# A change to a kernel

A Trainium2 kernel in Tile. Each change is traced through the code before it is run; then its result is given, and at the end why.

## The inputs

From the reference program:

~~~python
D_MODEL = 1024
BATCH = 1
SEQ = 256
DEPTH = 2
N_A = (DEPTH + 1) // 2
N_B = DEPTH // 2
HEAD_DIM = 64
A_GROUPS = 3
A_HEADS_PER_GROUP = 5
A_HEADS = A_GROUPS * A_HEADS_PER_GROUP
A_WIDTH = A_HEADS * HEAD_DIM
DILATED_PATTERNS = ((128, 1), (512, 4), (2048, 16))
QUERY_BLOCK = 128
ROT_DIM = HEAD_DIM // 4
ROPE_THETA = 500000.0
NEG_INF = -1e30
CHUNK = 128
GMLP_HALF = 2 * D_MODEL
GMLP_GROUPS = 8
N_EXPERT_GROUPS = 4
EXPERTS_PER_GROUP = 4
N_EXPERTS = N_EXPERT_GROUPS * EXPERTS_PER_GROUP
TOP_K_INNER = 2
D_EXPERT = 256
EPS = 1e-6
kernel_name = "hybrid_dilated_attn_gmlp_hmoe_encoder"
_drawn_inputs = setup_inputs
def setup_inputs(seed: int = 0) -> dict:
    key = jax.random.key(seed)
    ks = jax.random.split(key, 24)
    f32 = jnp.float32
    def nrm(k, shape, fan_in, s=1.0):
        return jax.random.normal(k, shape, f32) * (s * fan_in ** -0.5)
    def gain(k, shape):
        return 1.0 + 0.02 * jax.random.normal(k, shape, f32)
    D = D_MODEL
    return {
        "x": jax.random.normal(ks[0], (BATCH, SEQ, D), f32),
        "c": jax.random.normal(ks[1], (BATCH, D), f32),
        "norm_mix": gain(ks[2], (DEPTH, D)),
        "norm_ffn": gain(ks[3], (DEPTH, D)),
        "w_ada": nrm(ks[4], (DEPTH, D, 6 * D), D, 0.5),
        "b_ada": 0.01 * jax.random.normal(ks[5], (DEPTH, 6 * D), f32),
        "a_w_qkv": nrm(ks[6], (N_A, D, 3 * A_WIDTH), D),
        "a_w_o": nrm(ks[7], (N_A, A_WIDTH, D), A_WIDTH),
        "b_w_in": nrm(ks[8], (N_B, D, 2 * GMLP_HALF), D),
        "b_v_gain": gain(ks[9], (N_B, GMLP_HALF)),
        "b_w_s": nrm(ks[10], (N_B, GMLP_GROUPS, CHUNK, CHUNK), CHUNK),
        "b_b_s": 1.0 + 0.01 * jax.random.normal(ks[11], (N_B, GMLP_GROUPS, CHUNK), f32),
        "b_w_o": nrm(ks[12], (N_B, GMLP_HALF, D), GMLP_HALF),
        "r_w_group": nrm(ks[13], (DEPTH, D, N_EXPERT_GROUPS), D),
        "r_b_group": 0.01 * jax.random.normal(ks[14], (DEPTH, N_EXPERT_GROUPS), f32),
        "r_w_expert": nrm(ks[15], (DEPTH, N_EXPERT_GROUPS, D, EXPERTS_PER_GROUP), D),
        "r_b_expert": 0.01 * jax.random.normal(ks[16], (DEPTH, N_EXPERT_GROUPS, EXPERTS_PER_GROUP), f32),
        "e_w_gate": nrm(ks[17], (DEPTH, N_EXPERTS, D, D_EXPERT), D),
        "e_w_up": nrm(ks[18], (DEPTH, N_EXPERTS, D, D_EXPERT), D),
        "e_w_down": nrm(ks[19], (DEPTH, N_EXPERTS, D_EXPERT, D), D_EXPERT),
        "final_norm": gain(ks[20], (D,)),
    }
def setup_inputs(seed=0):
    import zlib
    import numpy as np
    out = dict(_drawn_inputs(seed))
    spreads = {}
    factors = {'norm_mix': 4.728,
     'norm_ffn': 3.771,
     'b_ada': 2.864,
     'b_v_gain': 8.0,
     'b_b_s': 8.0,
     'r_b_group': 5.013,
     'r_b_expert': 8.0,
     'final_norm': 2.951}
    for name, (base, spread) in spreads.items():
        noise = np.random.default_rng([zlib.crc32(name.encode()), seed]).standard_normal(out[name].shape)
        drawn = base * np.exp(spread * noise) if base else spread * noise
        out[name] = __import__('jax').numpy.asarray(drawn.astype(out[name].dtype))
    for name, factor in factors.items():
        out[name] = (out[name] * factor).astype(out[name].dtype)
    return out
~~~

## The kernel

This version passes the check below. Parts that the changes do not touch are left out, as marked.

~~~python
from contextlib import ExitStack
import concourse.bass as bass
import concourse.tile as tile
from concourse import mybir
from concourse._compat import with_exitstack
F32 = mybir.dt.float32
F32R = mybir.dt.float32r
BF16 = mybir.dt.bfloat16
I32 = mybir.dt.int32
U32 = mybir.dt.uint32
AF = mybir.ActivationFunctionType
OP = mybir.AluOpType
AX = mybir.AxisListType
PSUM = bass.MemoryType.PSUM
P = 128
D = 1024
T = 256
DC = D // P
NB = T // P
NH = 15
HD = 64
NE = 16
CAP = 32
SL = 2 * CAP
NEG = -1e30
EPS = 1e-6
W8, W4, K1 = 18, 8, 8
W2 = 8
F_Y = (4, 0, 0, 0)
RG = 0
I_LN = 1
W3 = 2
QA = 1
A_B = ((3, 0, 0, 0), (0, 0, 0, 0))
A_C = (1, 4, 6)
LB = 0
A_G = (1, 2, 1, 1, 1)
A_J = (1, 2, 3, 4, 5, 6, 7)
A_V, A_S, A_O = (3, 4, 6, 7), (0, 1, 1, 1, 1, 1, 1, 1, 1, 1, 1, 1, 1), (0, 0, 0, 1, 1, 1, 1, 1)
A_E = ((0, 0, 0, 0, 0, 0, 0, 0), (0, 0, 0, 0, 0, 0, 0, 0))
ON_PE = (tuple(range(12, 24)), tuple(range(0, 8)))
C_ID, C_IOTA, C_I16, C_G16, C_COS, C_SIN, C_FOLD, C_N = 0, 128, 160, 176, 192, 208, 224, 256
K_B, K_NORM, K_VG, K_C, K_S, K_N = 0, 96, 128, 144, 152, 160
@with_exitstack
def encoder(ctx: ExitStack, tc: tile.TileContext, a: dict, out: bass.AP, dbg=None):
    nc = tc.nc
    ctx.enter_context(tc.manual_schedule())
    const = ctx.enter_context(tc.tile_pool(name="const", bufs=1))
    w8 = ctx.enter_context(tc.tile_pool(name="w8", bufs=W8))
    w4 = ctx.enter_context(tc.tile_pool(name="w4", bufs=W4))
    k1 = ctx.enter_context(tc.tile_pool(name="k1", bufs=K1))
    sm = ctx.enter_context(tc.tile_pool(name="sm", bufs=3))
    ps = ctx.enter_context(tc.tile_pool(name="ps", bufs=1, space=PSUM))
    def big(name, shape=(P, 2048), dt=F32):
        return w8.tile(list(shape), dt, name=name, tag="w8")
    def mid(name, shape=(P, D), dt=F32):
        return w4.tile(list(shape), dt, name=name, tag="w4")
    def small(name, shape=(P, T), dt=F32):
        return k1.tile(list(shape), dt, name=name, tag="k1")
    def warm(n):
        p = bank("warm")
        for _ in range(n):
            mm(p, zeros.to_broadcast([P, P]), zeros.to_broadcast([P, 512]), start=True, stop=True)
    def load(name, src, shape=(P, 2048)):
        t = big(name, shape)
        nc.sync.dma_start(t, src)
        return t
    def bank(name, shape=(P, 512)):
        return ps.tile(list(shape), F32, name=name, tag="b", bufs=4)
    def bank2(name, shape=(P, 1024)):
        return ps.tile(list(shape), F32, name=name, tag="s", bufs=2)
    mm = nc.tensor.matmul
    V, S, G = nc.vector, nc.scalar, nc.gpsimd
    def rows(src, n):
        return bass.AP(tensor=src.tensor, offset=src.offset, ap=[[0, P], [1, n]])
    X = [const.tile([P, D], F32, name=f"X{b}") for b in range(NB)]
    cact = const.tile([P, D], F32, name="cact")
    cz = const.tile([P, DC, 37], F32, name="cz")
    G.memset(cz, 0.0)
    cst = const.tile([P, C_N], F32, name="cst")
    cols = const.tile([P, K_N], F32, name="cols")
    nc.sync.dma_start(cols, a["cols"])
    nc.sync.dma_start(cst, a["cst"][:, 0:C_N])
    trif = small("trif", (P, P))
    nc.sync.dma_start(trif, a["cst"][:, C_N:C_N + P])
    for b in range(NB):
        nc.sync.dma_start(X[b], a["x"][b * P:(b + 1) * P, :])
    rb = const.tile([P, 48], F32, name="rb")
    ident = cst[:, C_ID:C_ID + P]
    iota = cst[:, C_IOTA:C_IOTA + CAP]
    junk = const.tile([P, 512], BF16, name="junk")
    nhalf = const.tile([P, 1], F32, name="nhalf")
    G.memset(nhalf, -0.5)
    tri = const.tile([P, P], BF16, name="tri")
    G.tensor_copy(tri, trif)
    ones = const.tile([P, 1], BF16, name="ones")
    G.memset(ones, 1.0)
    zeros = const.tile([P, 1], BF16, name="zeros")
    G.memset(zeros, 0.0)
    sg = [const.tile([P, NB, 2, SL], F32, name=f"sg{i}") for i in range(2)]
    for t in sg:
        G.memset(t, 0.0)
    sx = const.tile([P, NB, 2, SL], F32R, name="sx")
    G.memset(sx.bitcast(F32), 0.0)
    modc = [const.tile([P, 48], F32, name=f"modc{l}") for l in range(2)]
    GS = {}
    FN, fin = [], []
    ada_next = [0]
    gt = {}
    def ada_cols(l, i):
        if i < 8:
            return (i, 8 + i)
        if i < 12:
            return (16 + 2 * (i - 8), 17 + 2 * (i - 8))
        if i < 20:
            return (24 + i - 12, 32 + i - 12)
        return (40 + 2 * (i - 20), 41 + 2 * (i - 20))
    def gains(l, f, j0, j1):
        if (l, f) not in GS:
            GS[l, f] = (const.tile([P, DC], F32, name=f"G{l}{f}"), const.tile([P, DC], F32, name=f"B{l}{f}"))
        g, b = GS[l, f]
        sh, sc = (24, 32) if f else (0, 8)
        kb = K_B + 48 * l
        kn = K_NORM + 16 * l + 8 * f
        for j in [slice(j0, j1)]:
            o = lambda base: slice(base + j0, base + j1)
            V.tensor_tensor(g[:, j], modc[l][:, o(sc)], cols[:, o(kb + sc)], op=OP.add)
            V.scalar_tensor_tensor(g[:, j], g[:, j], 1.0, cols[:, o(kn)], op0=OP.add, op1=OP.mult)
            V.tensor_tensor(b[:, j], modc[l][:, o(sh)], cols[:, o(kb + sh)], op=OP.add)
    def row_gate(l, f):
        ada_upto(24 * l + (24 if f else 12))
        c0 = 40 if f else 16
        col = sm.tile([P, DC], F32, name="gcol")
        V.tensor_tensor(col, modc[l][:, c0:c0 + 8], cols[:, K_B + 48 * l + c0:K_B + 48 * l + c0 + 8], op=OP.add)
        g = mid("gt")
        row_of(g, col)
        gt[l, f] = g
    def row_of(out, col):
        for h in range(2):
            p = bank("pgt", (P, 4, P))
            for j in range(4):
                nc.tensor.transpose(p[:, j, :], col[:, 4 * h + j:4 * h + j + 1].to_broadcast([P, P]), ident)
            S.activation(out[:, h * 512:(h + 1) * 512], p.rearrange("p a b -> p (a b)"), AF.Copy)
    ada_wait = []
    def ada_load(n):
        for _ in range(n):
            l, i = divmod(ada_next[0], 24)
            ada_next[0] += 1
            ada_wait.append((l, i, load("wada", a["w_ada"][l, i])))
    def ada(n, ahead=0):
        for _ in range(n):
            if not ada_wait:
                ada_load(1)
            l, i, w = ada_wait.pop(0)
            if i in ON_PE[l]:
                ada_mm(l, i, w)
            else:
                ada_tile(l, i, w)
                if i == 19:
                    gains(l, 1, 0, 8)
        if ahead > len(ada_wait):
            ada_load(ahead - len(ada_wait))
    acc, rows_done = {}, []
    def ada_mm(l, i, w):
        i0, i1 = ON_PE[l][0], ON_PE[l][-1]
        if i == i0:
            acc[l] = bank("pada")
        e = 5 - (i - i0) // 2
        for q in range(4):
            k = 4 * (i % 2) + q
            mm(acc[l][q * 32:(q + 1) * 32, :], cz[:, k, e:e + 32], w[:, q * 512:(q + 1) * 512], start=(i == i0),
               stop=(i == i1), skip_group_check=True)
        if i == i1:
            t = mid("arow", (P, 512))
            S.activation(t, acc[l], AF.Copy)
            rows_done.append((l, i0 // 2, (i1 + 1 - i0) // 2, t))
    def ada_close():
        while rows_done:
            l, r0, n, t = rows_done.pop(0)
            p = bank("pcol", (P, 4, n))
            for q in range(4):
                mm(p[:, q, :], t[:, q * P:(q + 1) * P], cst[:, C_FOLD:C_FOLD + n], start=True, stop=True)
            V.tensor_copy(modc[l][:, 4 * r0:4 * (r0 + n)].rearrange("p (r q) -> p q r", q=4), p)
            gains(l, 0 if r0 == 0 else 1, 0, 8)
    def ada_tile(l, i, w):
        for h, c in enumerate(ada_cols(l, i)):
            V.scalar_tensor_tensor(w[:, h * D:(h + 1) * D], w[:, h * D:(h + 1) * D], 1.0, cact, op0=OP.mult, op1=OP.mult,
                                   accum_out=modc[l][:, c:c + 1])
    def ada_upto(n):
        while ada_next[0] - len(ada_wait) < n:
            ada(1)
        ada_close()
    def square(src, n, ss):
        S.activation(junk, src[:, n * 512:(n + 1) * 512], AF.Square, scale=1.0 / 32.0,
                     accum_out=ss[:, n:n + 1])
    def rstd(ss):
        V.scalar_tensor_tensor(ss[:, 2:3], ss[:, 0:1], EPS, ss[:, 1:2], op0=OP.add, op1=OP.add)
        r = sm.tile([P, 1], F32, name="rstd")
        G.tensor_tensor(r, ss[:, 2:3], nhalf, op=OP.pow)
        return r
    def sums():
        return [sm.tile([P, 3], F32, name="ss") for b in range(NB)]
    def turn_x(xT, b, h, eng):
        p = bank("ptr", (P, 4, P))
        for j in range(4):
            nc.tensor.transpose(p[:, j, :], X[b][:, (4 * h + j) * P:(4 * h + j + 1) * P], ident)
        o = xT[:, 4 * h:4 * h + 4, b * P:(b + 1) * P]
        if eng is S:
            S.activation(o, p, AF.Copy)
        else:
            eng.tensor_copy(o, p)
    def turn_all(squares=True):
        xT = big("xT", (P, DC, T))
        for h in range(2):
            for b in range(NB):
                turn_x(xT, b, h, V if h == squares else S)
                if squares and h == 0:
                    square(X[b], 1, fin[b])
        return xT, [rstd(fin[b]) for b in range(NB)]
    def row_scale(rs):
        p = bank("prs", (P, T))
        for b in range(NB):
            nc.tensor.transpose(p[:, b * P:(b + 1) * P], rs[b].to_broadcast([P, P]), ident)
        r = small("rsr")
        V.tensor_copy(r, p)
        return r
    def natural(x):
        return x.rearrange("p (m r) -> p r m", r=2)
    def parity(x):
        return x.rearrange("p (r m) -> p r m", r=2)
    def modulate(l, j, xT, rsr, hx, w, n, done=None):
        g, bb = GS[l, 0]
        t = small("hj")
        if l:
            V.scalar_tensor_tensor(t, xT[:, j, :], g[:, j:j + 1], rsr, op0=OP.mult, op1=OP.mult)
        else:
            V.scalar_tensor_tensor(parity(t), natural(xT[:, j, :]), g[:, j:j + 1], natural(rsr), op0=OP.mult,
                                   op1=OP.mult)
        fresh = not done
        if fresh:
            done = mid("whi", dt=F32R), mid("wlo", dt=F32R)
            S.activation(done[0][:, :n], w, AF.Copy)
        S.activation(hx[0][:, j, :], t, AF.Identity, bias=bb[:, j:j + 1])
        V.scalar_tensor_tensor(hx[1][:, j, :], t, bb[:, j:j + 1], hx[0][:, j, :].bitcast(F32), op0=OP.add,
                               op1=OP.subtract)
        if fresh:
            V.tensor_tensor(done[1][:, :n], w, done[0][:, :n].bitcast(F32), op=OP.subtract)
        return [done]
    def split(w, n, m=P):
        hi, lo = mid("whi", dt=F32R), mid("wlo", dt=F32R)
        S.activation(hi[:m, :n], w, AF.Copy)
        V.tensor_tensor(lo[:m, :n], w, hi[:m, :n].bitcast(F32), op=OP.subtract)
        return hi, lo
    def residual(y, g, b, n):
        sl = slice(n * 512, (n + 1) * 512)
        t = mid("rt", (P, 512))
        V.tensor_tensor(t, y[:, sl], g[:, sl], op=OP.mult)
        V.tensor_tensor(X[b][:, sl], X[b][:, sl], t, op=OP.add)
        if (b, n) == (0, 0):
            fin[:] = sums()
        if n == 0:
            square(X[b], n, fin[b])
    RT = {}
    def router_load(l):
        RT[l] = small("wr", (P, DC, 32))
        nc.sync.dma_start(RT[l], a["w_r"][l])
    def router_prep(l):
        ada_upto(24 * l + 20)
        g, bb = GS[l, 1]
        wr = RT[l]
        wg = const.tile([P, DC, 32], F32, name="wg", tag="wg", bufs=1)
        V.tensor_tensor(wg, wr, g[:, :, None].to_broadcast([P, DC, 32]), op=OP.mult)
        p = bank("plb", (P, 24))
        for k in range(DC):
            mm(p, bb[:, k:k + 1].to_broadcast([P, P]), wr[:, k, 0:24], start=(k == 0), stop=(k == 7))
        lb = sm.tile([P, 24], F32, name="lb", bufs=1)
        V.tensor_tensor(lb, p, rb[:, 24 * l:24 * l + 24], op=OP.add)
        RT[l] = (wg, lb)
    def three(x, w):
        return ((x[0], w[0]), (x[1], w[0]), (x[0], w[1]))
    WTS = {}
    def weights(l, p, part):
        w = WTS.setdefault((l, p), {})
        if part not in w and p < 8:
            w[part] = True
            if part < 2:
                for e in range(2):
                    w[e, part] = load("wgu", a["e_gu"][l, 2 * p + e, part])
            else:
                for e in range(2):
                    w[2, e] = load("wdn", a["e_dn"][l, 2 * p + e], (P, 2, D))
    def attention():
        csil = sm.tile([P, DC], F32, name="csil", bufs=1)
# ... lines 294 to 312 left out
        def acc(b, n):
            return pq[b, n][:, :480] if n < 2 else pk[b][:, (n - 2) * 512:(n - 2) * 512 + 480]
        def project(o, j, w):
            for b in range(NB):
                for i, (x_, w_) in enumerate(three(hx, w)):
                    for n in range(2):
                        mm(o(b, n), x_[:, j, b * P:(b + 1) * P], w_[:, n * 480:(n + 1) * 480],
                           start=(j == 0 and i == 0), stop=(j == 7 and i == 2))
        for j in range(DC):
            if j:
                wa[j] = load("wada", a["w_ada"][0, j])
            w = load("wqk", a["w_qk"][j], (P, 1920))
            if j:
                ada_tile(0, j, wa[j])
            gains(0, 0, j, j + 1)
            ws = modulate(0, j, xT, rsr, hx, w[:, 0:960], 960)
            ws.append(split(w[:, 960:1920], 960))
            for u in range(2):
                project(lambda b, n: acc(b, 2 * u + n), j, ws[u])
        ada_next[0] = DC
        wv = {0: load("wv", a["w_v"][0], (P, 2, 960))}
        vs = {0: split(wv[0][:, 0, :], 960)}
        QK = [big("QK", (P, 30, HD)) for b in range(NB)]
# ... lines 336 to 344 left out
        VV = big("VV", (P, NB, 960))
        QT = [big("QT", (P, 8, T)) for _ in range(2)]
        def rope(b):
            r1, r2 = QK[b][:, :, 0:8], QK[b][:, :, 8:16]
            cos = cst[:, None, C_COS + 8 * b:C_COS + 8 * b + 8].to_broadcast([P, 30, 8])
            sin = cst[:, None, C_SIN + 8 * b:C_SIN + 8 * b + 8].to_broadcast([P, 30, 8])
            t = mid("rope", (P, 4, 30, 8))
            V.tensor_tensor(t[:, 0], r1, cos, op=OP.mult)
            V.tensor_tensor(t[:, 1], r2, sin, op=OP.mult)
            V.tensor_tensor(t[:, 2], r2, cos, op=OP.mult)
            V.tensor_tensor(t[:, 3], r1, sin, op=OP.mult)
            V.tensor_tensor(r1, t[:, 0], t[:, 1], op=OP.subtract)
            V.tensor_tensor(r2, t[:, 2], t[:, 3], op=OP.add)
        def turn_qk(b, u):
            p = bank2("pT", (P, 8, P))
            for c in range(8):
                w = P if c < 7 else HD
                src = QK[b].rearrange("p h d -> p (h d)")[:, u * 960 + c * P:u * 960 + c * P + w]
                nc.tensor.transpose(p[:w, c, :], src, ident)
            sl = slice(b * P, (b + 1) * P)
            S.activation(QT[u][:, 0:7, sl], p[:, 0:7, :], AF.Copy)
            V.tensor_copy(QT[u][:HD, 7, sl], p[:HD, 7, :])
        pav, PT, prob, tot = {}, {}, {}, {}
        mask = []
        def score(s):
            h, qb = divmod(s, 2)
            p = bank2("pS")
            own = slice(qb * P, (qb + 1) * P)
            for g, (c0, keys) in enumerate(((128, slice(0, T)), (512, own), (384, own))):
                i = 3 * h + g
                r = slice((i % 2) * HD, (i % 2) * HD + HD)
                mm(p[:, c0:c0 + keys.stop - keys.start], QT[0][r, i // 2, own], QT[1][r, i // 2, keys],
                   start=True, stop=True)
            return p
        def soften(s, p):
            e = mid("prob", (P, 512))
            mn = sm.tile([P, 1], F32, name="mn")
            V.tensor_tensor_reduce(e, p[:, 128:640], mask[0][:, s % 2, :], -0.125, -NEG, OP.add, OP.min, mn)
            tot[s] = sm.tile([P, 1], F32, name="tot")
            S.activation(e, e, AF.Exp, bias=mn, scale=-1.0, accum_out=tot[s])
            prob[s] = e
        def normalise(s):
            ri = sm.tile([P, 1], F32, name="ri")
            V.reciprocal(ri, tot.pop(s))
            V.tensor_scalar_mul(prob[s], prob[s], ri)
        def turn(s):
            h, qb = divmod(s, 2)
            if qb == 0:
                PT[h] = PT[h - 1] if h % 2 else big("PT", (P, 2, 4, T))
            e = prob.pop(s)
            p = bank("pP", (P, 4, P))
            for c in range(4):
                nc.tensor.transpose(p[:, c, :], e[:, c * P:(c + 1) * P], ident)
            S.activation(PT[h][:, h % 2, :, qb * P:(qb + 1) * P], p, AF.Copy)
        def values(h):
            for g in range(3):
                i = 3 * h + g
                c = i // 2
                if i % 2 == 0:
                    pav[c] = bank("pav", (P, T))
                r = slice((i % 2) * HD, (i % 2) * HD + HD)
                for kb in range(NB):
                    v = VV[:, kb, i * HD:(i + 1) * HD]
                    if g == 0:
                        mm(pav[c][r, :], v, PT[h][:, h % 2, kb, :], start=(kb == 0), stop=(kb == NB - 1),
                           skip_group_check=True)
                    else:
                        own = slice(kb * P, (kb + 1) * P)
                        mm(pav[c][r, own], v, PT[h][:, h % 2, 4 - g, own], start=(kb == 0), stop=True,
                           skip_group_check=True)
                if i % 2 == 1 or i == NH - 1:
                    w = P if i % 2 else HD
                    S.activation(natural(ox[0][:w, c, :]), parity(pav[c][:w, :]), AF.Copy)
                    V.tensor_tensor(natural(ox[1][:w, c, :]), parity(pav[c][:w, :]),
                                    natural(ox[0][:w, c, :].bitcast(F32)), op=OP.subtract)
        for j in range(DC):
            if j + 1 < DC:
                if (j + 1) % 2 == 0:
                    wv[j + 1] = load("wv", a["w_v"][(j + 1) // 2], (P, 2, 960))
                if j == 5:
                    mask.append(load("mask", a["mask"], (P, NB, 512)))
                vs[j + 1] = split(wv[(j + 1) // 2 * 2][:, (j + 1) % 2, :], 960)
            else:
                soften(0, score(0))
            project(lambda b, n: pv[b, n][:, :480], j, vs.pop(j))
            if j < 2:
                rope(j)
            elif 3 <= j < 7:
                turn_qk((j - 3) % 2, (j - 3) // 2)
            if j in A_V:
                ada(1)
            if j == 7:
                ada(0, 3)
        router_load(0)
        nc.sync.dma_start(rb, rows(a["rb"], 48))
        for b in range(NB):
            for n in range(2):
                o = VV[:, b, n * 480:(n + 1) * 480]
                if n:
                    V.tensor_copy(o, pv[b, n][:, :480])
                else:
                    S.activation(o, pv[b, n][:, :480], AF.Copy)
        ox = (big("ohi", (P, 8, T), F32R), big("olo", (P, 8, T), F32R))
        wo = {}
        def load_wo(i):
            if i < 3:
                wo[i] = load("wo", a["w_o"][2 * i * P:(2 * i + 2) * P, :].rearrange("(k p) d -> p k d", p=P), (P, 2, D))
            else:
                wo[i] = big("wo", (P, 2, D))
                nc.sync.dma_start(wo[i][:, 0, :], a["w_o"][6 * P:7 * P, :])
                nc.sync.dma_start(wo[i][:HD, 1, :], a["w_o"][7 * P:7 * P + HD, :])
        def split_wo(c):
            m = P if c < 7 else HD
            return split(wo[c // 2][:m, c % 2, :], D, m)
        y, ws = [], {}
        def project_out(c):
            m = P if c < 7 else HD
            for d in (c, c + 1, c + 2):
                if d < 8 and d not in ws:
                    if d % 2 == 0 and d // 2 not in wo:
                        load_wo(d // 2)
                    ws[d] = split_wo(d)
            if c < 6:
                for b in range(NB):
                    proj_out(y, b, ox, ws[c], c, m, c == 0, False)
        for s in range(1, 13):
            if s < 10:
                p = score(s)
            if A_S[s]:
                ada(1, 3)
            if 2 <= s < 12:
                turn(s - 2)
            if 1 <= s < 11:
                normalise(s - 1)
            if s < 10:
                soften(s, p)
            if s >= 4 and s % 2 == 0:
                values((s - 4) // 2)
            if s in (6, 8):
                load_wo(s // 2 - 3)
            if s == 8:
                ws[0] = split_wo(0)
            if s >= 10:
                if s == 10:
                    y += [bank2("y") for b in range(NB)]
                project_out(s - 10)
        for c in range(3, 8):
            project_out(c)
            ada(A_O[c], 3 if c < 7 else 0)
            if c == 3:
                ada_close()
            if c == 4:
                row_gate(0, 0)
                weights(0, 0, 0)
                weights(0, 0, 1)
            if c == 6:
                router_prep(0)
                weights(0, 0, 2)
            if c == 7:
                ada_load(3 - len(ada_wait))
                weights(0, 1, 0)
                weights(0, 1, 1)
                ada_load(LB)
        for n in range(2):
            for b in range(NB):
                for c in (6, 7):
                    proj_out(y, b, ox, ws[c], c, P if c < 7 else HD, False, c == 7, (n,))
                residual(y[b], gt[0, 0], b, n)
    def proj_out(y, b, x, w, c, m, first, last, ns=(0, 1)):
        for i, (x_, w_) in enumerate(three(x, w)):
            for n in ns:
                mm(y[b][:, n * 512:(n + 1) * 512], x_[:m, c, b * P:(b + 1) * P], w_[:m, n * 512:(n + 1) * 512],
                   start=(first and i == 0), stop=(last and i == 2))
    IN, INS = {}, {}
    def in_load(j):
        if j not in IN:
            IN[j] = load("win", a["w_in"][j])
    def in_split(j, u):
        if (j, u) not in INS:
            INS[j, u] = split(IN[j][:, u * D:(u + 1) * D], D)
        return INS[j, u]
    def gating():
        xT, rs = turn_all(False)
        rsr = row_scale(rs)
        warm(W2)
        hx = (big("hhi", (P, DC, T), F32R), big("hlo", (P, DC, T), F32R))
        pq = {(b, n): bank("pq") for b in range(NB) for n in range(2)}
        pk = [bank2("pk") for b in range(NB)]
        def acc(b, n):
            return pq[b, n] if n < 2 else pk[b][:, (n - 2) * 512:(n - 1) * 512]
        win, ws = {}, {}
        def fetch_load(t):
            if t < 8 and t not in win:
                win[t] = load("win", a["w_in"][8 + t])
        def fetch(i):
            if i < 16:
                t = i // 2
                fetch_load(t)
                ws[i] = split(win[t][:, (i % 2) * D:(i % 2 + 1) * D], D)
        wo, wos = {}, {}
        def fetch_o(c):
            if c < 16:
                if c % 2 == 0:
                    wo[c // 2] = load("bwo", a["b_wo"][c // 2], (P, 2, D))
                wos[c] = split(wo[c // 2][:, c % 2, :], D)
        for j in range(DC):
            if j + 1 < DC:
                in_load(j + 1)
            if j == 6:
                fetch_load(0)
            if j == 7:
                fetch_load(1)
            if j in A_J:
                ada(1)
            wj = modulate(1, j, xT, rsr, hx, IN[j][:, 0:D], D, INS.get((j, 0)))
            wj.append(in_split(j, 1))
            for u in range(2):
                for b in range(NB):
                    for i, (x_, w_) in enumerate(three(hx, wj[u])):
                        for n in range(2):
                            mm(acc(b, 2 * u + n), x_[:, j, b * P:(b + 1) * P], w_[:, n * 512:(n + 1) * 512],
                               start=(j == 0 and i == 0), stop=(j == 7 and i == 2))
        vv = [big("vv") for b in range(NB)]
        gx = ([big("ghi", (P, 8, T), F32R) for _ in range(2)], [big("glo", (P, 8, T), F32R) for _ in range(2)])
        st = [sm.tile([P, 4, 6], F32, name="bst") for b in range(NB)]
        fetch(0)
        fetch(1)
        for n in range(4):
            for b in range(NB):
                S.activation(vv[b][:, n * 512:(n + 1) * 512], acc(b, n), AF.Gelu)
                V.bn_stats(st[b][:, n, :], vv[b][:, n * 512:(n + 1) * 512])
        def layer_norm():
            mv = [sm.tile([P, 2], F32, name="bmv") for b in range(NB)]
            r = [sm.tile([P, 2], F32, name="lrs") for b in range(NB)]
            for b in range(NB):
                V.bn_aggr(mv[b], st[b].rearrange("p a b -> p (a b)"))
                V.tensor_scalar_add(r[b][:, 0:1], mv[b][:, 1:2], EPS)
                G.tensor_tensor(r[b][:, 1:2], r[b][:, 0:1], nhalf, op=OP.pow)
            for b in range(NB):
                V.tensor_scalar(vv[b], vv[b], mv[b][:, 0:1], r[b][:, 1:2], op0=OP.subtract, op1=OP.mult)
        ada(A_G[0])
        wb = big("wb", (P, 2, 8, P))
        wsb, bsb = wb[:, 0], wb[:, 1]
        nc.sync.dma_start(wsb, a["w_s"])
        row_of(bsb.rearrange("p a b -> p (a b)"), cols[:, K_S:K_S + 8])
        uT = {}
        held = []
        def gate_split():
            while held:
                c, tf = held.pop(0)
                hi = gx[0][c // 8][:, c % 8, :]
                S.activation(hi, tf, AF.Copy)
                V.tensor_tensor(gx[1][c // 8][:, c % 8, :], tf, hi.bitcast(F32), op=OP.subtract)
        def gate_chunk(c):
            gate_split()
            p = bank("pvs", (P, T))
            for b in range(NB):
                mm(p[:, b * P:(b + 1) * P], vv[b][:, c * P:(c + 1) * P], wsb[:, c // 2, :], start=True, stop=True)
            t = small("gch", (P, NB, P))
            V.scalar_tensor_tensor(t, p.rearrange("p (b q) -> p b q", b=NB), cols[:, K_VG + c:K_VG + c + 1],
                                   bsb[:, c // 2:c // 2 + 1, :].to_broadcast([P, NB, P]), op0=OP.mult, op1=OP.add)
            tf = t.rearrange("p b q -> p (b q)")
            V.tensor_tensor(tf, tf, uT[c // 4][:, c % 4, :], op=OP.mult)
            held.append((c, tf))
        for n in range(4):
            pu = [bank("pu", (P, 2, T)) for _ in range(2)]
            for q in range(4):
# ... lines 612 to 618 left out
                for k in range(2):
                    kc = 2 * q + k
                    for f in range(4):
                        for u, (x_, w_) in enumerate(three(hx, w)):
                            mm(pu[f // 2][:, f % 2, :], w_[:, k * 512 + f * P:k * 512 + (f + 1) * P], x_[:, kc, :],
                               start=(kc == 0 and u == 0 and f % 2 == 0), stop=(kc == 7 and u == 2),
                               skip_group_check=True)
                if n > 0:
                    gate_chunk(4 * (n - 1) + q)
                if A_G[1 + n] > q // 2 and q % 2 == QA:
                    ada(1)
            uT[n] = mid("uT", (P, 4, T))
            for u in range(2):
                S.activation(uT[n][:, 2 * u:2 * u + 2, :], pu[u], AF.Gelu)
        y = [bank2("y") for b in range(NB)]
        for c in range(16):
# ... lines 635 to 643 left out
            if c in A_C:
                ada(min(1, 48 + len(ada_wait) - ada_next[0]))
            if c == 9:
                row_gate(1, 0)
# ... lines 648 to 658 left out
    def experts(l):
# ... lines 660 to 678 left out
        L = sm.tile([P, NB, 24], F32, name="L", bufs=1)
        for b in range(NB):
            mm(pt[:, b, :], lt[:, b * P:(b + 1) * P], cst[:, C_FOLD:C_FOLD + 32], start=True, stop=True)
        ada(A_B[l][0])
        y = [bank2("y") for b in range(NB)]
        fills = [(b, n) for b in range(NB) for n in range(2)]
        def fill(k):
            for _ in range(k):
                b, n = fills.pop(0)
                sl = slice(n * 512, (n + 1) * 512)
                mm(y[b][:, sl], ident, X[b][:, sl], start=True, stop=False, skip_group_check=True)
        def gate_at(i):
            if l == 1 and RG == i:
                row_gate(l, 1)
        fill(F_Y[0])
# ... lines 694 to 696 left out
        m8 = sm.tile([P, 2, NB, 8], F32, name="m8", bufs=1)
        i8 = sm.tile([P, 2, NB, 8], U32, name="i8", bufs=1)
# ... lines 699 to 704 left out
        ls = sm.tile([P, NB, NE], F32, name="ls", bufs=1)
# ... lines 706 to 711 left out
        oh = sm.tile([P, 2, NB, NE], F32, name="oh", bufs=1)
        for k in range(2):
            V.tensor_tensor(oh[:, k], i16, i8[:, 1, :, k:k + 1].to_broadcast([P, NB, NE]), op=OP.is_equal)
        a16 = sm.tile([P, NB, NE], BF16, name="a16", bufs=1)
# ... lines 716 to 724 left out
        rk = sm.tile([P, NB, NE], F32, name="rk", bufs=1)
# ... lines 726 to 732 left out
        mb = sm.tile([P, NB, 8], F32, name="mb", bufs=1)
        V.tensor_reduce(mb, pc.rearrange("p b (q e) -> p b q e", e=2), axis=AX.X, op=OP.max)
        z = sm.tile([P, NB, 5], F32, name="z", bufs=1)
# ... lines 736 to 738 left out
        dn = sm.tile([P, 2, NB], F32, name="dn", bufs=1)
# ... lines 740 to 746 left out
        gf = sm.tile([P, NB, NE], F32, name="gate", bufs=1)
        V.tensor_tensor(gf, oh[:, 0], oh[:, 1], op=OP.add)
        def weigh(p):
            t = sg[p % 2]
            es = slice(2 * p, 2 * p + 2)
            for b in range(NB):
                G.tensor_tensor(t[:, b, :, b * CAP:(b + 1) * CAP], sel[:, b, es, :].bitcast(F32),
                                gf[:, b, es, None].to_broadcast([P, 2, CAP]), op=OP.mult)
            return t
        mc = sm.tile([P, 2, 8], F32, name="mc", bufs=1)
        V.tensor_tensor(mc[:, 0, :], mb[:, 0, :], mb[:, 1, :], op=OP.max)
        nx = sm.tile([P, 8], I32, name="nx", bufs=1)
# ... lines 759 to 762 left out
        def gather(o, d0, d1):
            pg = {}
            for xi, x_ in enumerate((xhi, xlo)):
                for d in range(d0, d1):
                    if d % 4 == 0 and xi == 0:
                        xeT[o, d // 4] = big("xeT", (P, 4, 8, SL))
                    if xi == 0:
                        pg[d] = bank("pg", (P, 8, SL))
                    for b in range(NB):
                        mm(pg[d][:, :, b * CAP:(b + 1) * CAP], x_[:, b, d * P:(d + 1) * P],
                           sel[:, b, 8 * o:8 * o + 8, :], start=(b == 0 and xi == 0), stop=(xi == 1),
                           skip_group_check=True)
            for d in range(d0, d1):
                t = xeT[o, d // 4][:, d % 4]
                if d % (2 if o or l else 4):
                    S.activation(t, pg[d], AF.Identity, bias=bb[:, d:d + 1], scale=g[:, d:d + 1])
                else:
                    V.tensor_scalar(t, pg[d], g[:, d:d + 1], bb[:, d:d + 1], op0=OP.mult, op1=OP.add)
        def gate_up(p, o, x):
            n = 512 // len(o)
            for i, t in enumerate(o):
                for k in range(DC):
                    for e in range(2):
                        c = (k % 4) * 512 + i * n
                        mm(t[e * SL:(e + 1) * SL, 0:n], x(k, e), WTS[l, p][e, k // 4][:, c:c + n],
                           start=(k == 0), stop=(k == 7), skip_group_check=True)
        def slots(src, t=None):
            t = bank("pst", (P, T)) if t is None else t[:, 0:T]
            for b in range(NB):
                nc.tensor.transpose(t[:, b * P:(b + 1) * P], src[:, b].rearrange("p e c -> p (e c)"), ident)
            gs_ = sm.tile([P, 1], F32, name="gs", bufs=4)
            S.activation(junk[:, :T], t, AF.Copy, accum_out=gs_)
            st = small("ST", dt=F32R)
            V.tensor_scalar(st, t, 0.0, None, op0=OP.is_gt)
            return gs_, st
        def activate(gate, up, gs_):
            s = small("silu")
            S.activation(s, gate, AF.Silu)
            V.scalar_tensor_tensor(s, up, gs_, s, op0=OP.mult, op1=OP.mult)
            return s
        def turn(s, t=None):
            t = bank("pat", (P, 2, P)) if t is None else t[:, 0:T].rearrange("p (f q) -> p f q", f=2)
            for f in range(2):
                nc.tensor.transpose(t[:, f, :], s[:, f * P:(f + 1) * P], ident)
            o = small("atT", (P, 2, P))
            V.tensor_copy(o, t)
            return o
        def down(p, at, ts=(None, None), Y=None, last=False):
            hi, lo, w = Y or (mid("yhi", dt=F32R), mid("ylo", dt=F32R), mid("yw"))
            for n in range(2):
                t = bank("pd") if ts[n] is None else ts[n]
                for f in range(2):
                    for e in range(2):
                        mm(t[e * SL:(e + 1) * SL, :], at[:, f, e * SL:(e + 1) * SL],
                           WTS[l, p][2, e][:, f, n * 512:(n + 1) * 512], start=(f == 0), stop=(f == 1),
                           skip_group_check=True)
                sl = slice(n * 512, (n + 1) * 512)
                V.tensor_tensor(w[:, sl], t, gt[l, 1][:, sl], op=OP.mult)
                if not last or n == 0:
                    S.activation(hi[:, sl], w[:, sl], AF.Copy)
                if not last:
                    V.tensor_tensor(lo[:, sl], w[:, sl], hi[:, sl].bitcast(F32), op=OP.subtract)
            if last:
                sl = slice(0, 512)
                V.tensor_tensor(lo[:, sl], w[:, sl], hi[:, sl].bitcast(F32), op=OP.subtract)
            return hi, lo, w
        def scatter(st, Y, first, last, bs=(0, 1), ns=(0, 1)):
            for b in bs:
                for xi in range(2):
                    for n in ns:
                        mm(y[b][:, n * 512:(n + 1) * 512], st[:, b * P:(b + 1) * P],
                           Y[xi][:, n * 512:(n + 1) * 512], start=(first and xi == 0),
                           stop=(last and xi == 1), skip_group_check=True)
        def extra(p):
            v = nc.values_load(nx[0:1, p:p + 1], min_val=0, max_val=3)
            with tc.If(v > 0):
                rx = sm.tile([P, NB, 2], F32, name="rx", bufs=1)
                V.tensor_copy(rx, rk[:, :, 2 * p:2 * p + 2])
                with tc.For_i(0, v, 1):
                    V.tensor_scalar_add(rx, rx, -float(CAP))
                    gx = small("gx", (P, NB, 2, SL))
                    for b in range(NB):
                        V.tensor_tensor(sx[:, b, :, b * CAP:(b + 1) * CAP], iota[:, None, :].to_broadcast([P, 2, CAP]),
                                        rx[:, b, :, None].to_broadcast([P, 2, CAP]), op=OP.is_equal)
                    for b in range(NB):
                        V.tensor_tensor(gx[:, b], sx[:, b].bitcast(F32),
                                        gf[:, b, 2 * p:2 * p + 2, None].to_broadcast([P, 2, SL]), op=OP.mult)
                    sxf = sx.rearrange("p b e c -> p b (e c)")
                    xr = mid("xr")
                    tx = [bank("px") for _ in range(3)]
                    for n in range(2):
                        t = tx[n]
                        for b in range(NB):
                            for xi, x_ in enumerate((xhi, xlo)):
                                mm(t, sxf[:, b, :], x_[:, b, n * 512:(n + 1) * 512], start=(b == 0 and xi == 0),
                                   stop=(b == 1 and xi == 1))
                        if n:
                            V.tensor_copy(xr[:, n * 512:(n + 1) * 512], t)
                        else:
                            S.activation(xr[:, n * 512:(n + 1) * 512], t, AF.Copy)
                    Y = mid("yhi", dt=F32R), mid("ylo", dt=F32R), mid("yw")
                    xe = Y[2].rearrange("p (d s) -> p d s", d=DC)
                    for h in range(2):
                        t = tx[2 - 2 * h].rearrange("p (a b) -> p a b", a=4)
                        for j in range(4):
                            nc.tensor.transpose(t[:, j, :], xr[:, (4 * h + j) * P:(4 * h + j + 1) * P], ident)
                        for j in range(4):
                            d = 4 * h + j
                            if h:
                                V.tensor_scalar(xe[:, d, :], t[:, j, :], g[:, d:d + 1], bb[:, d:d + 1],
                                                op0=OP.mult, op1=OP.add)
                            else:
                                S.activation(xe[:, d, :], t[:, j, :], AF.Identity, bias=bb[:, d:d + 1],
                                             scale=g[:, d:d + 1])
                    gs_, st = slots(gx, tx[1])
                    gate_up(p, (tx[2], tx[0]), lambda k, e: xe[:, k, e * SL:(e + 1) * SL])
                    Y = down(p, turn(activate(tx[2][:, 0:T], tx[0][:, 0:T], gs_), tx[1]), (tx[0], tx[2]), Y)
                    for n in range(2):
                        scatter(st, Y, False, False, ns=(n,))
        weights(l, 0, 0)
        weights(l, 0, 1)
        weights(l, 0, 2)
        weights(l, 1, 0)
        weights(l, 1, 1)
        gather(0, 0, 4)
        fill(F_Y[2])
        gate_at(2)
        ada(A_B[l][1])
        gather(0, 4, 6)
        fill(F_Y[3])
        gate_at(3)
        ada(A_B[l][2])
        gather(0, 6, 8)
        fill(len(fills))
        nxt = slots(weigh(0))
        sgn = weigh(1)
        ada(A_B[l][3])
        prev = None
        for p in range(8):
            gs_, st = nxt
            pgu[p] = bank("pgu")
            gate_up(p, [pgu[p]], lambda k, e: xeT[p // 4, k // 4][:, k % 4, 2 * (p % 4) + e, :])
            weights(l, p + 1, 2)
            if p > 3:
                weights(l, p + 2, 0)
            if l == 1 and p == 7:
                FN.append(load("fn", rows(a["fn"], D), (P, D)))
            if p == 0 and l == 0:
                ada_close()
                row_gate(l, 1)
            extra(p)
            weights(l, p + 2, 0)
            weights(l, p + 2, 1)
            act = activate(pgu[p][:, 0:T], pgu[p][:, T:2 * T], gs_)
            if p + 1 < 8:
                nxt = slots(sgn)
                if p + 2 < 8:
                    sgn = weigh(p + 2)
            if p < 4:
                gather(1, 2 * p, 2 * p + 2)
            ada(A_E[l][p])
            if prev:
                scatter(*prev, False, False, (0,))
            at = turn(act)
            if prev:
                scatter(*prev, False, False, (1,))
            prev = (st, down(p, at, last=p == 7))
        if l == 0:
            in_load(0)
            ada_load(1)
            in_split(0, 0)
        st, Y = prev
        for b in range(NB):
            s = st[:, b * P:(b + 1) * P]
            mm(y[b][:, 0:512], s, Y[0][:, 0:512], start=False, stop=False, skip_group_check=True)
            mm(y[b][:, 512:D], s.bitcast(F32), Y[2][:, 512:D], start=False, stop=True,
               skip_group_check=True)
            mm(y[b][:, 0:512], s, Y[1][:, 0:512], start=False, stop=True, skip_group_check=True)
        (store if l else refresh)(y)
    def refresh(y):
        fin[:] = sums()
        for b in range(NB):
            for n in range(2):
                sl = slice(n * 512, (n + 1) * 512)
                V.tensor_copy(X[b][:, sl], y[b][:, sl])
                square(X[b], n, fin[b])
    def store(y):
        ss = sums()
        z = big("z", (P, NB, D))
        junk2 = mid("junk", dt=BF16)
        for b in range(NB):
            S.activation(junk2, y[b], AF.Square, scale=1.0 / 32.0, accum_out=ss[b][:, 0:1])
        r = [sm.tile([P, 1], F32, name="rstd") for b in range(NB)]
        for b in range(NB):
            V.tensor_scalar_add(ss[b][:, 1:2], ss[b][:, 0:1], EPS)
            G.tensor_tensor(r[b], ss[b][:, 1:2], nhalf, op=OP.pow)
            V.tensor_tensor(z[:, b, :], y[b], FN[0], op=OP.mult)
        for b in range(NB):
            for n in range(2):
                sl = slice(n * 512, (n + 1) * 512)
                o = mid("o", (P, 512))
                if b:
                    V.tensor_scalar_mul(o, z[:, b, sl], r[b])
                else:
                    S.activation(o, z[:, b, sl], AF.Copy, scale=r[b])
                (nc.scalar if n else nc.sync).dma_start(out[b * P:(b + 1) * P, sl], o)
    attention()
    if dbg: dbg("X_attn", X)
    experts(0)
    if dbg: dbg("X_moe0", X)
    gating()
    if dbg: dbg("X_gate", X)
    experts(1)
def _layout(np, i):
    f = lambda n: np.asarray(i[n])
    ada = f("w_ada").transpose(0, 2, 1).reshape(2, 6, DC, P, D)
    tiles = []
    for s in (0, 3):
        tiles.append(np.stack([ada[:, s], ada[:, s + 1]], axis=3))
        tiles.append(ada[:, s + 2].reshape(2, 4, 2, P, D).transpose(0, 1, 3, 2, 4))
    w_ada = np.concatenate(tiles, axis=1).reshape(2, 24, P, 2 * D)
    w_row = f("w_ada").reshape(2, 2, 4, P, 12, 512).transpose(0, 4, 1, 3, 2, 5).reshape(2, 24, P, 2 * D)
    for l in range(2):
        w_ada[l, ON_PE[l]] = w_row[l, ON_PE[l]]
    perm = [g * 5 + h for h in range(5) for g in range(3)]
    qkv = f("a_w_qkv")[0].reshape(D, 3, NH, HD)[:, :, perm, :].reshape(DC, P, 3, NH * HD)
    w_qk = qkv[:, :, 0:2].reshape(DC, P, 2 * NH * HD)
    w_v = qkv[:, :, 2].reshape(4, 2, P, NH * HD).transpose(0, 2, 1, 3)
    w_o = f("a_w_o")[0].reshape(NH, HD, D)[perm].reshape(NH * HD, D)
    w_in = f("b_w_in")[0]
    w_u = w_in[:, :2 * D].reshape(2, 4, P, 4, 512).transpose(3, 0, 2, 1, 4).reshape(8, P, 2 * D)
    w_in = np.concatenate([w_in[:, 2 * D:].reshape(8, P, 2 * D), w_u], axis=0)
    w_s = f("b_w_s")[0].transpose(2, 0, 1)
    b_wo = f("b_w_o")[0].reshape(8, 2, P, D).transpose(0, 2, 1, 3)
    gu = np.stack([f("e_w_gate"), f("e_w_up")], axis=3).reshape(2, NE, 2, 4, P, 512)
    e_gu = gu.transpose(0, 1, 2, 4, 3, 5).reshape(2, NE, 2, P, 2048)
    e_dn = f("e_w_down").reshape(2, NE, 2, P, D).transpose(0, 1, 3, 2, 4).reshape(2, NE, P, 2048)
    w_r = np.zeros((2, P, DC, 32), np.float32)
    w_r[..., 0:4] = f("r_w_group").reshape(2, DC, P, 4).transpose(0, 2, 1, 3)
    w_r[..., 8:24] = f("r_w_expert").transpose(0, 2, 1, 3).reshape(2, DC, P, 16).transpose(0, 2, 1, 3)
    rb = np.concatenate([f("r_b_group"), np.full((2, 4), NEG, np.float32), f("r_b_expert").reshape(2, 16)],
                        axis=1).reshape(1, 48)
    col = lambda v, n: v.reshape(n, P).T
    cols = np.concatenate([col(f("b_ada").reshape(-1), 96)]
                          + [col(f(n)[l], DC) for l in range(2) for n in ("norm_mix", "norm_ffn")]
                          + [col(f("b_v_gain")[0], 16), col(f("c")[0], DC),
                             col(f("b_b_s").reshape(-1), 8)], axis=1)
    cst = np.zeros((P, C_N + P), np.float32)
    cst[:, C_ID:C_ID + P] = np.eye(P)
    k = np.arange(P)
    cst[:, C_N:C_N + P] = k[:, None] <= k[None, :]
# ... lines 1014 to 1030 left out
def kernel(**inputs):
    import numpy as np
    import concourse.bacc as bacc
    from concourse.bass_utils import run_bass_kernel_spmd
    arrays = _layout(np, inputs)
    nc = bacc.Bacc("TRN2", target_bir_lowering=False, num_devices=1)
    a = {n: nc.dram_tensor(n, v.shape, F32, kind="ExternalInput").ap() for n, v in arrays.items()}
    out = nc.dram_tensor("out", (T, D), F32, kind="ExternalOutput").ap()
    with tile.TileContext(nc) as tc:
        encoder(tc, a, out)
    r = run_bass_kernel_spmd(nc, [arrays], core_ids=[0])
    return r.results[0]["out"].reshape(1, T, D)
~~~

## The check

Each version is built for the chip and then run in the instruction-level simulator with its race detector on. The run must end, and the outputs must be finite and agree with the reference within bounds. A version can fail by a data race, a semaphore race, a deadlock, NaN or inf, wrong values, a read of memory that it has not written, or a refusal by the build. The simulator fills memory that was never written with NaN and refuses most reads of bytes that still belong to an earlier tile. Tile gives a tile its slot at its first write; tiles of one tag take their slots in the order in which the code first writes them, while other ready work may be reordered; a deadlock over slots is found when the kernel is built.

## Change 1, to the kernel above

~~~diff
--- before.py
+++ after.py
@@ -31,14 +31,14 @@
 I_LN = 1
 W3 = 2
 QA = 1
-A_B = ((3, 0, 0, 0), (0, 0, 0, 0))
+A_B = ((0, 0, 0, 0), (0, 0, 0, 0))
 A_C = (1, 4, 6)
-LB = 0
 A_G = (1, 2, 1, 1, 1)
 A_J = (1, 2, 3, 4, 5, 6, 7)
-A_V, A_S, A_O = (3, 4, 6, 7), (0, 1, 1, 1, 1, 1, 1, 1, 1, 1, 1, 1, 1), (0, 0, 0, 1, 1, 1, 1, 1)
-A_E = ((0, 0, 0, 0, 0, 0, 0, 0), (0, 0, 0, 0, 0, 0, 0, 0))
-ON_PE = (tuple(range(12, 24)), tuple(range(0, 8)))
+A_V, A_S, A_O = (3, 4, 6, 7), (0, 1, 1, 1, 1, 1, 1, 1, 1, 0, 0, 0, 0), (0, 0, 0, 1, 0, 1, 1, 1)
+A_L = (0, 1, 0, 0, 2, 2, 0, 0)
+A_E = ((2, 1, 1, 0, 0, 2, 2, 0), (0, 0, 0, 0, 0, 0, 0, 0))
+ON_PE = (tuple(range(12, 20)), ())
 C_ID, C_IOTA, C_I16, C_G16, C_COS, C_SIN, C_FOLD, C_N = 0, 128, 160, 176, 192, 208, 224, 256
 K_B, K_NORM, K_VG, K_C, K_S, K_N = 0, 96, 128, 144, 152, 160
 @with_exitstack
@@ -156,8 +156,9 @@
                 ada_mm(l, i, w)
             else:
                 ada_tile(l, i, w)
-                if i == 19:
-                    gains(l, 1, 0, 8)
+                if i == 19 or (l, i) == (1, 7):
+                    gains(l, int(i == 19), 0, 8)
+        ahead = min(ahead, 24 - ada_next[0] + len(ada_wait))
         if ahead > len(ada_wait):
             ada_load(ahead - len(ada_wait))
     acc, rows_done = {}, []
@@ -484,6 +485,8 @@
                 load_wo(s // 2 - 3)
             if s == 8:
                 ws[0] = split_wo(0)
+            if s == 9:
+                ada_close()
             if s >= 10:
                 if s == 10:
                     y += [bank2("y") for b in range(NB)]
@@ -491,8 +494,6 @@
         for c in range(3, 8):
             project_out(c)
             ada(A_O[c], 3 if c < 7 else 0)
-            if c == 3:
-                ada_close()
             if c == 4:
                 row_gate(0, 0)
                 weights(0, 0, 0)
@@ -501,10 +502,9 @@
                 router_prep(0)
                 weights(0, 0, 2)
             if c == 7:
-                ada_load(3 - len(ada_wait))
                 weights(0, 1, 0)
                 weights(0, 1, 1)
-                ada_load(LB)
+                ada_load(3)
         for n in range(2):
             for b in range(NB):
                 for c in (6, 7):
@@ -899,11 +899,14 @@
         ada(A_B[l][3])
         prev = None
         for p in range(8):
+            ada(A_E[l][p])
+            if l == 0:
+                ada_load(A_L[p])
             gs_, st = nxt
             pgu[p] = bank("pgu")
             gate_up(p, [pgu[p]], lambda k, e: xeT[p // 4, k // 4][:, k % 4, 2 * (p % 4) + e, :])
             weights(l, p + 1, 2)
-            if p > 3:
+            if p > 3 and l:
                 weights(l, p + 2, 0)
             if l == 1 and p == 7:
                 FN.append(load("fn", rows(a["fn"], D), (P, D)))
@@ -920,7 +923,6 @@
                     sgn = weigh(p + 2)
             if p < 4:
                 gather(1, 2 * p, 2 * p + 2)
-            ada(A_E[l][p])
             if prev:
                 scatter(*prev, False, False, (0,))
             at = turn(act)
~~~

### Trace

1. Hunks in order.
- Constants: `A_B[0][0]` goes 3 to 0. `LB` goes. `A_S[9..12]` become 0 and `A_O[4]` becomes 0. `A_L` is new, and `A_E[0]` becomes (2,1,1,0,0,2,2,0). `ON_PE` becomes (12..19, ()), touching the `w_ada` layout, bank `pada`, mid `arow` and `modc`.
- `ada`: `gains` also runs at (1,7), and `ahead` is capped at layer 0's remaining tiles.
- Scores loop: `ada_close()` at s == 9 (bank `pcol`), removed from c == 3.
- c == 7: `ada_load(3)` after the weights, tag w8.
- Expert loop: `ada` and `ada_load` move to the loop head; the early `weights(l, p + 2, 0)` becomes l == 1 only.

2. Tile walk in attention. After the projection `ada_next` is 8. `A_V` processes 8..11. `ada(0, 3)` has ahead = min(3, 12) = 3 and loads 12, 13, 14. s=1 processes 12 and loads 15; s=4 processes 15 and loads 18; s=8 processes 19 and loads 22, so 20, 21, 22 wait and `ada_next` is 23. c=3 processes 20 with ahead = min(3, 24-23+2) = 3 and loads 23. c=4 processes none; its cap is 3 with three waiting. c=5 processes 21 (cap 2), c=6 processes 22 (cap 1), c=7 processes 23. Then `ada_load(3)` takes layer 1 tiles 0, 1, 2. No tile is skipped or repeated.

3. Does the shorter PE group compute the right columns? i0=12, i1=19, and `e = 5 - (i - i0) // 2` runs 5, 5, 4, 4, ... 2, 2. The window `cz[:, k, e:e + 32]` stays within 37 columns. `start` is set at i=12 in each of four 32-partition quadrants, which the Trainium skill's PSUM page gives as independent accumulation regions of a bank. `stop` comes at 19. `rows_done` gets (0, 6, 4, t), and `modc[0][:, 24:40]` splits into r=4, q=4, matching `p` of (P, 4, 4). Each `pcol` matmul has `start=True` and no follower accumulating, so clearing bits costs nothing. Columns 24..39 are shift and scale, and `gains(l, 0 if r0 == 0 else 1, 0, 8)` picks f=1. This closes.

4. Who writes columns 40..47 now? Tiles 20..23 are outside `ON_PE[0]`, so `ada_tile` writes `40+2*(i-20)` and the next. `_layout` leaves them as gate pairs from `ada[:, s + 2]`, since only `ON_PE[l]` entries are overwritten by `w_row`. The host and device choose the layout by the same tuple. `row_gate(0, 1)` at p=0 follows tile 23, so no unwritten column is read.

5. The empty tuple: `w_ada[l, ON_PE[l]]` with l=1 is an index by an empty sequence. NumPy casts an empty sequence index to integer, and both sides have shape (0, P, 2048). In the kernel `i in ON_PE[l]` is false for all of layer 1, so `ON_PE[l][0]` in `ada_mm` is never evaluated for it. Layer 1 tiles 0..7 keep the stacked shift/scale layout, which `ada_cols` maps to (i, 8+i).

6. Readers of moved closes. `router_prep(0)` at c=6 calls `ada_upto(20)`, where 24-1 = 23 is enough, and reads `GS[0, 1]`, written at s=9. Layer 1's `GS[1, 0]` is first read in gating's `modulate`; its writer is `gains(l, int(i == 19), 0, 8)` at (1,7). Does (1,7) run in time? p0: `ada(2)` does 0, 1. p1: does 2, loads 3. p2: does 3. p4: loads 4, 5. p5: does 4, 5, loads 6, 7. p6: does 6, 7 and calls `gains`. After the loop `ada_load(1)` takes tile 8. Gating therefore starts with 32 processed and tile 8 waiting. The passing code reaches the same state: 12 tiles from `A_S`, 5 from `A_O`, 3 from `A_B`, then one load. Gating's later counts (7+1+5+3 = 16) finish 8..23.

7. Negative `ahead`: in experts(1) `ada(0)` gives min(0, 24-48) = -24, and `if ahead > len(ada_wait)` is false. No load beyond tile 47 follows.

8. PSUM slots at s=8..10. `pada` is released after its copy at s=8, earlier than before. `pav[4]` opens in `values(2)` and ends in `values(3)`; between come `pP` of turn 7, `pcol` and `pP` of turn 8. That is four banks at most, with `bufs=4`. Closes.

9. Mids at s=8..10: prob(7), `arow`, prob(8), one split pair and prob(9) make 6. After `ada_close` frees `arow`, three split pairs and prob(9) make 7 of 8. Closes.

10. Could w8 run out in experts(0), now that three ada tiles survive the router? At entry: pair 0 has 6, pair 1 has 4, ada 3, so 13. `xhi` and `xlo` are created in omitted lines; taken as w8 tiles of (P, 2, D), they make 15, and the two `xeT` tiles 17. `xT`, if still held, makes 18, the limit.

11. Expert loop, live w8 tiles:
- p0: 17, ada(2) to 15, `weights(1, 2)` to 17; `extra` frees four and four load, 17; `xeT[1, 0]` 18; `down` frees two, 16.
- p1: ada 15, load 16, wdn 18 before `extra`; 18 after the exchange; 16 after `down`.
- p2: ada 15, wdn 17, exchange 17, `xeT[1, 1]` 18, then 16.
- p3: wdn 18; gate_up frees two `xeT`; after exchange 16, then 14.
- p4: ada load 16, wdn 18 before `extra`; then 16.
- p5: ada 14, load 16, wdn 18; then 16.
- p6: ada 14, wdn 16, and no more pairs are loaded.

The suspicion is a hidden persistent tile making 19 before `extra`, where a load on the sync queue would wait on a release behind the conditional.

12. Test of that suspicion. In the passing code at p4 the live set is four persistent tiles (two X halves, two `xeT`), 6 for pair 4 and 4 for pair 5, which is 14. Then `weights(l, p + 1, 2)` and the early `weights(l, p + 2, 0)` bring 18, also before `extra(p)`. A further tile still held at p4, such as a `sel` in w8 (`weigh` reads it up to p=5), would already have made 19 there. The guard `if p > 3 and l:` exchanges those two tiles for the two ada tiles. The budget closes at exactly 18; only a tile dying before p4 remains unseen.

13. Engine and order checks. The moved `ada_tile` runs on Vector with SBUF operands `w` and `cact`, written long before, and `modc[1]` is a resident tile. Its load precedes it in code, and Tile generates the wait. `extra` touches only mid and small tags and PSUM banks, so an outstanding `wada` DMA is not an operand inside it. `LB` is gone with its only printed use.

14. Weighing. Layout, column coverage and first reads all close. The riskiest new access is the `wada` load at p1, p4 and p5 with w8 full before `extra`; it closes on the 18-tile count and, at p4 and p5, on `if p > 3 and l:`. The residual risk is the omitted allocations at the head of `experts`. The forecast is that the version passes.

Verdict before the run: it passes the check (chance of passing: 85 in 100).

### Result

The version passed the check.

## Why change 1 passed

A near version deadlocked:

~~~text
DeadlockException: Deadlock detected!
Tile wgu_2410 (needed by I-2411, InstDMACopy from kernel.py::66) is waiting for a slot of tag 'w8' of pool 'w8' (bufs=18); all of that tag's slots are held by wada_2385, wada_2387, wdn_2182, wdn_2184, wdn_2406, wdn_2408, wgu_2100, wgu_2102, wgu_2104, wgu_2106, wgu_2321, wgu_2323, wgu_2325, wgu_2327, xeT_1681, xeT_2120, xhi_1347, xlo_1348.
If the tiles on a line above must be live at the same time, raise bufs= for their tag or give some of them another tag.
  line 1041, in kernel: with tile.TileContext(nc) as tc:
~~~

From that version to this one:

~~~diff
--- before.py
+++ after.py
@@ -907,5 +907,5 @@
             gate_up(p, [pgu[p]], lambda k, e: xeT[p // 4, k // 4][:, k % 4, 2 * (p % 4) + e, :])
             weights(l, p + 1, 2)
-            if p > 3:
+            if p > 3 and l:
                 weights(l, p + 2, 0)
             if l == 1 and p == 7:
~~~

The deciding place is the p == 4 trip of `experts(0)`, and `if p > 3 and l:` keeps it right. The held list reads as 2 `wada` from `A_L[4]`, 4 `wgu` and 2 `wdn` of pair 4 (2100 to 2106, 2182, 2184), 4 `wgu` and 2 `wdn` of pair 5 (2321 to 2327, 2406, 2408), 2 `xeT`, `xhi` and `xlo`: 18 of `bufs=18`. The assignment to pairs follows from write order.

With `if p > 3:` the near version asks for a nineteenth tile, `wgu_2410`, likely pair 6, before `extra(p)`. Pair 4's `wgu` tiles are still read by `gate_up` inside `extra(p)`, `xhi` and `xlo` by its matmuls, and the `wdn` tiles later. The load stands before the block whose end would free a slot.

With `and l`, layer 0 loads pair 6 after `extra(p)`, when four `wgu` slots come free. At p == 5 the count is again 18 before `extra`. The kernel before the change kept the early load safely: no `wada` was outstanding at p == 4, so 14 + 2 + 2 = 18. The deciding rule, that a tile waits for a free slot of its tag, comes from the message; the counts come from the code.

On a chip. No chip run of this version is shown, and a pass in the simulator leaves that open.

The trace in hindsight. The forecast was right. Steps 11 and 12 decided it: the recounted 14, 16, 18 at p4 match the held list, and the guard is named as what exchanges two weight tiles for two `wada`.

Step 13 is false in "`extra` touches only mid and small tags and PSUM banks": it also reads w8 tiles, the `WTS` weights, `xhi` and `xlo`, and writes `rx` from `sm`. Step 11 itself relied on `extra` holding the weights. Step 1 says that `ada_load` moves to the loop head; only `ada` moves, and the call `ada_load(A_L[p])` is new.

Step 10 assumed `xhi` and `xlo` were w8 tiles from left-out lines; the message confirms it. It shows neither `xT` nor a hidden tile in w8 at p4, closing the doubts of steps 11 and 12 there. The pass settles the earlier trips in the build.

To carry over. When prefetched tiles are moved into a loop that already loads weights under the same tag, count live slots just before each conditional block that still reads the old weights, and drop or delay an early load that would exceed `bufs`.
